# A change to a kernel

A Trainium2 kernel in Tile for eight cores. Each change is traced through the code before it is run; then its result is given, and at the end why.

## The inputs

From the reference program:

~~~python
D_MODEL = 1024
BATCH = 1
SEQ = 1024
DEPTH = 1
CHUNK = 64
EPS = 1e-6
CONV_CH = D_MODEL
CONV_WIDTH = 31
SGU_CH = D_MODEL
SGU_GROUPS = 8
SGU_GROUP_CH = SGU_CH // SGU_GROUPS
SGU_BLOCK = 128
IN_WIDTH = 2 * CONV_CH + 2 * SGU_CH + 2 * D_MODEL
PEER_HEADS = 8
PEER_N_KEYS = 128
PEER_N_EXPERTS = PEER_N_KEYS * PEER_N_KEYS
PEER_TOPK = 16
PEER_D_KEY = 256
PEER_D_HALF = PEER_D_KEY // 2
PEER_TOKEN_BLOCK = 128
kernel_name = "hybrid_conv_sgu_peer_adaln_block"
_drawn_inputs = setup_float32
def setup_float32(seed: int = 0) -> dict:
    key = jax.random.key(0)
    ks = jax.random.split(key, 24)
    f32 = jnp.float32
    L, D = DEPTH, D_MODEL
    def nrm(k, shape, scale):
        return jax.random.normal(k, shape, f32) * scale
    return {
        "x": nrm(ks[0], (BATCH, SEQ, D), 1.0),
        "c": nrm(ks[1], (BATCH, D), 1.0),
        "w_ada": nrm(ks[2], (L, D, 6 * D), 0.5 * D ** -0.5),
        "b_ada": nrm(ks[3], (L, 6 * D), 0.01),
        "g_norm1": 1.0 + nrm(ks[4], (L, D), 0.02),
        "w_in": nrm(ks[5], (L, D, IN_WIDTH), D ** -0.5),
        "conv_dw_w": nrm(ks[6], (L, CONV_WIDTH, CONV_CH), CONV_WIDTH ** -0.5),
        "conv_dw_b": nrm(ks[7], (L, CONV_CH), 0.01),
        "conv_ln_g": 1.0 + nrm(ks[8], (L, CONV_CH), 0.02),
        "conv_ln_b": nrm(ks[9], (L, CONV_CH), 0.01),
        "w_conv_out": nrm(ks[10], (L, CONV_CH, D), CONV_CH ** -0.5),
        "sgu_ln_g": 1.0 + nrm(ks[11], (L, SGU_CH), 0.02),
        "sgu_ln_b": nrm(ks[12], (L, SGU_CH), 0.01),
        "w_spatial": nrm(ks[13], (L, SGU_GROUPS, SGU_BLOCK, SGU_BLOCK), SGU_BLOCK ** -0.5),
        "b_spatial": 1.0 + nrm(ks[14], (L, SGU_GROUPS, SGU_BLOCK), 0.02),
        "w_sgu_out": nrm(ks[15], (L, SGU_CH, D), SGU_CH ** -0.5),
        "w_out": nrm(ks[16], (L, D, D), D ** -0.5),
        "g_norm2": 1.0 + nrm(ks[17], (L, D), 0.02),
        "w_query": nrm(ks[18], (L, D, PEER_HEADS * PEER_D_KEY), D ** -0.5),
        "sub_keys": nrm(ks[19], (L, PEER_HEADS, 2, PEER_N_KEYS, PEER_D_HALF), PEER_D_HALF ** -0.5),
        "expert_u": nrm(ks[20], (L, PEER_N_EXPERTS, D), D ** -0.5),
        "expert_v": nrm(ks[21], (L, PEER_N_EXPERTS, D), 1.0),
        "g_final": 1.0 + nrm(ks[22], (D,), 0.02),
    }
def setup_float32(seed=0):
    import zlib
    import numpy as np
    out = dict(_drawn_inputs(seed))
    spreads = {}
    factors = {'g_norm1': 3.98,
     'conv_dw_b': 64.0,
     'conv_ln_g': 200.0,
     'conv_ln_b': 200.0,
     'sgu_ln_g': 99.017,
     'sgu_ln_b': 200.0,
     'b_spatial': 85.835,
     'g_final': 22.046,
     'g_norm2': 46.895}
    for name, (base, spread) in spreads.items():
        noise = np.random.default_rng([zlib.crc32(name.encode()), seed]).standard_normal(out[name].shape)
        drawn = base * np.exp(spread * noise) if base else spread * noise
        out[name] = jnp.asarray(drawn.astype(out[name].dtype))
    for name, factor in factors.items():
        out[name] = (out[name] * factor).astype(out[name].dtype)
    return out
def setup_inputs():
    return {k: jnp.asarray(v).astype(jnp.bfloat16) for k, v in setup_float32(0).items()}
~~~

## The kernel

This version passes the check below. Parts that the changes do not touch are left out, as marked.

~~~python
from concourse import mybir
import concourse.bass as bass
from concourse.masks import make_identity
from concourse.kernels.custom_comms.mesh import tile_mesh_einops_device
BF = mybir.dt.bfloat16
F32 = mybir.dt.float32
U32 = mybir.dt.uint32
ALU = mybir.AluOpType
ACT = mybir.ActivationFunctionType
AX = mybir.AxisListType
EIGHT = ("core_a", "core_b", "hbm")
GROUPS = [list(range(8))]
EPS = 1e-6
DVE_TAPS = 17
ND = 96
NS = 32
STEPS = 32
PT = 48
GT = 7
GS = 10
SPANS = ((0, 48, 64), (48, 32, 0), (80, 16, 64), (96, 32, 32))
def input_shard_spec():
    return {
        "conv_dw_w": (None, None, EIGHT),
        "conv_dw_b": (None, EIGHT),
    }
def kernel(tc, ins, outs):
    nc = tc.nc
    V, S, T = nc.vector, nc.scalar, nc.tensor
    pid = nc.sync.partition_id()
    def a2a(out, in_, pattern):
        tile_mesh_einops_device(tc, out, in_, rearrange=pattern, replica_groups=GROUPS)
    def gather(out, in_, pattern):
        tile_mesh_einops_device(tc, out, in_, repeat=pattern, replica_groups=GROUPS)
    with tc.sbuf_pool(name="sb", bufs=1) as pool, tc.psum_pool(name="ps", bufs=1) as pp, \
            tc.manual_schedule(engines={mybir.EngineType.PE, mybir.EngineType.SP, mybir.EngineType.DVE, mybir.EngineType.Activation, mybir.EngineType.Pool}):
        def t2(shape, dtype=BF, name="t2"):
            return pool.tile(shape, dtype, name=name, tag="t2k", bufs=8)
        def t4(shape, dtype=F32, name="t4"):
            return pool.tile(shape, dtype, name=name, tag="t4k", bufs=4)
        def mm(shape, dtype=F32, name="mm"):
            return pp.tile(shape, dtype, name=name, tag="mm", bufs=6)
        def sm(shape, dtype=F32, name="sm"):
            return pp.tile(shape, dtype, name=name, tag="sm", bufs=2)
        def keep(shape, dtype, name):
            return pool.tile(shape, dtype, name=name)
# ... lines 47 to 59 left out
        def rsqrt(out, in_, scale=1.0):
            n, f = out.shape
            V.tensor_scalar(out=out, in0=in_, scalar1=scale, scalar2=EPS, op0=ALU.mult, op1=ALU.add)
            nc.gpsimd.tensor_tensor(out=out, in0=out, in1=mhalf[0:n, 0:f], op=ALU.pow)
        epsb = keep([128, 1], F32, "epsb")
        nc.gpsimd.memset(epsb[:], EPS)
        def rsqrt_act(out, in_):
            S.activation(out=out, in_=in_, func=ACT.Sqrt, bias=epsb[0:out.shape[0], :])
            V.reciprocal(out, out)
# ... lines 69 to 72 left out
        DEP = mybir.DependencyInfo(mybir.DependencyClass.Sync, mybir.DependencyReason.DATA)
        def load(out, in_, after=None):
            d = nc.sync.dma_start(out=out, in_=in_)
            if after is not None:
                tc.add_manual_dep(d.ins, after.ins.name, DEP, reason="keep the exchange's path free")
            if len(issued) >= 4:
                tc.add_manual_dep(d.ins, issued[-4].ins.name, DEP, reason="pace the loads")
            issued.append(d)
        def rows(eng, tile_, dst, ap, n):
            eng.dma_start(out=tile_[dst:dst + n, :], in_=ap.rearrange("o (r c) -> (o r) c", c=128))
        rows(nc.sync, cr, 0, ins["c"][:, :], 8)
        rows(S, br, 0, ins["g_norm1"][:, :], 8)
        xt = pool.tile([128, 8, 1024], BF, name="xt", tag="s16a")
        wada = pool.tile([128, 8, 768], BF, name="wada", tag="wada")
        wav = ins["w_ada"][0].rearrange("(k p) c -> p k c", p=128)
        win = pool.tile([128, 6, 8, 128], BF, name="win", tag="gr0")
        wiv = ins["w_in"][0].rearrange("(k p) (s g c) -> p s k g c", p=128, s=6, g=8)
        def load_x(i, eng_load):
            eng_load(xt[:, i, :], ins["x"][0, i * 128:(i + 1) * 128, :])
        def load_win(s_, eng_load):
            eng_load(win[:, s_], wiv[:, s_, :, bass.ds(pid, 1), :].rearrange("p k o c -> p k (o c)"))
        def plain(o, i):
            nc.sync.dma_start(out=o, in_=i)
# ... lines 96 to 106 left out
        UT = pool.tile([128, 8, 2048], BF, name="UT", tag="s32u")
        sgu = pool.tile([128, 8, 1024], BF, name="sgu", tag="s32q")
# ... lines 109 to 116 left out
        S.activation(out=th[:], in_=cv[:], func=ACT.Tanh, scale=0.5)
# ... lines 118 to 124 left out
        def stats(i, act):
            junk = UT[:, i, 0:1024]
            if act:
                S.activation(out=junk, in_=xt[:, i, :], func=ACT.Square, accum_out=ssq[:, i:i + 1])
            else:
                V.scalar_tensor_tensor(out=junk, in0=xt[:, i, :], scalar=1.0, in1=xt[:, i, :],
                                       op0=ALU.mult, op1=ALU.mult, accum_out=ssq[:, i:i + 1])
        def diag(qt):
            cl = slice(2 * qt, 2 * qt + 2)
            nc.gpsimd.tensor_scalar(out=rr[:, cl], in0=ssq[:, cl], scalar1=1.0 / 1024, scalar2=EPS, op0=ALU.mult, op1=ALU.add)
            nc.gpsimd.tensor_tensor(out=rr[:, cl], in0=rr[:, cl], in1=mhalf[:, 0:2], op=ALU.pow)
            for i in (2 * qt, 2 * qt + 1):
                nc.gpsimd.tensor_scalar(out=dr[:, i, :], in0=ident[:], scalar1=rr[:, i:i + 1], scalar2=None, op0=ALU.mult)
        nT = pool.tile([128, 8, 1024], BF, name="nT", tag="s16b")
        def xhat_mm(qt):
            res = []
            for h in range(4):
                ps = mm([128, 2, 256], name="xps")
                for k in (0, 1):
                    for i in range(2):
                        T.matmul(ps[:, k, i * 128:(i + 1) * 128], lhsT=xt[:, 2 * qt + i, (2 * h + k) * 128:(2 * h + k + 1) * 128],
                                 rhs=dr[:, 2 * qt + i, :], start=True, stop=True)
                res.append(ps)
            return res
        def xhat_out(qt, pss):
            for k in (0, 2, 1, 3, 4, 6, 5, 7):
                dst = nT[:, k, qt * 256:(qt + 1) * 256]
                ps = pss[k // 2][:, k % 2, :]
                if k // 2 % 2 == 0:
                    S.activation(out=dst, in_=ps, func=ACT.Identity, scale=sc1[:, k:k + 1], bias=modT[:, k:k + 1])
                else:
                    V.tensor_scalar(out=dst, in0=ps, scalar1=sc1[:, k:k + 1], scalar2=modT[:, k:k + 1],
                                    op0=ALU.mult, op1=ALU.add)
        modT = keep([128, 48], F32, "modT")
        modb = keep([128, 6], F32, "modb")
        def modulation(j0, nj):
            mps = sm([128, nj, 2], name="mps")
            for j in range(nj):
                for k in range(8):
                    T.matmul(mps[:, j, :], lhsT=wada[:, k, (j0 + j) * 128:(j0 + j + 1) * 128], rhs=c2[:, k, :],
                             start=(k == 0), stop=(k == 7))
            return mps
        def modulation_out(mps, j0, nj):
            ml = keep([128, nj], F32, "modl%d" % j0)
            V.tensor_reduce(out=ml[:], in_=mps[:], axis=AX.X, op=ALU.add)
            V.tensor_tensor(out=modb[:, j0:j0 + nj], in0=ml[:], in1=vc[:, 8 + j0:8 + j0 + nj], op=ALU.add)
        def modulation_send(j0, nj):
            gather(modT[:, 8 * j0:8 * (j0 + nj)].rearrange("p (r j) -> p r j", r=8), modb[:, j0:j0 + nj], "R p j -> S p R j")
        stats(0, True)
        stats(1, False)
        diag(0)
# ... lines 176 to 184 left out
        modulation_send(0, 2)
        load_win(1, load)
        load_x(5, load)
        load_win(0, load)
        load_x(6, load)
        load_x(7, load)
        stats(2, True)
        stats(3, False)
        diag(1)
        load(wada[:, :, 256:768], wav[:, :, bass.ds(pid * 512 + 2048, 512)])
        for s_ in (3, 2):
            load_win(s_, load)
        rows(nc.sync, vr, 32, ins["conv_ln_g"][:, :], 8)
        rows(nc.sync, vr, 40, ins["conv_ln_b"][:, :], 8)
        rows(nc.sync, vr, 48, ins["g_norm2"][:, :], 8)
        nc.sync.dma_start(out=vr[56:64, :], in_=ins["g_final"].rearrange("(r c) -> r c", c=128))
        load(wsr[:], ins["w_spatial"][0].rearrange("g i j -> i g j"))
        load(gB, ins["sgu_ln_g"][0:1, :].partition_broadcast(128))
        load(bB, ins["sgu_ln_b"][0:1, :].partition_broadcast(128))
        load(bsB, ins["b_spatial"].rearrange("o g i -> o (g i)").partition_broadcast(128))
        load(xo, ins["x"][0, bass.ds(pid * 128, 128), :])
        for s_ in (4, 5):
            load_win(s_, load)
        uring = pool.tile([128, 6, 1024], BF, name="uring", tag="wada")
        uraw = []
        euv = ins["expert_u"].rearrange("o (r i p) d -> (o r) i p d", r=8, p=128)
        def load_u(n):
            for i in range(len(uraw), min(len(uraw) + n, done_u[0] + 6, 16)):
                u_ = uring[:, i % 6, :]
                load(u_, euv[bass.ds(pid, 1), i].rearrange("o p d -> (o p) d"))
                uraw.append(u_)
        done_u = [0]
        def u_transposes(n, pick=lambda i: True, hold=False, get=None, between=()):
            between = list(between)
            held = []
            for i in range(done_u[0], min(done_u[0] + n, 16)):
                load_u(i + 1 - len(uraw) if i >= len(uraw) else 0)
                ps = (get or sm)([128, 8, 128], BF, name="ups")
                for k in range(8):
                    if between:
                        between.pop(0)()
                    T.transpose(ps[:, k, :], uraw[i][:, k * 128:(k + 1) * 128], ident[:])
                held.append((i, ps, pick(i)))
                if not hold:
                    u_out(held)
                    held = []
                done_u[0] += 1
            return held
        def u_out(held):
            for i, ps, act in held:
                if act:
                    S.activation(out=UT[:, :, i * 128:(i + 1) * 128], in_=ps[:], func=ACT.Copy)
                else:
                    V.tensor_copy(UT[:, :, i * 128:(i + 1) * 128], ps[:])
        wcs = pool.tile([128, 2, 8, 1024], BF, name="wcs", tag="s32w")
# ... lines 240 to 244 left out
        sc2 = keep([128, 8], F32, "sc2")
        zp = t4([128, 30 + 1024], BF, name="zp")
        V.memset(zp[:, 0:30], 0.0)
        def pT(s_, hf):
            ps = mm([128, 512], name="pps")
            for k in range(8):
                T.matmul(ps[:], lhsT=win[:, s_, k, :], rhs=nT[:, k, hf * 512:(hf + 1) * 512], start=(k == 0), stop=(k == 7))
            return ps
        def pq(s_, qt):
            ps = mm([128, 256], name="pq")
            for k in range(8):
                T.matmul(ps[:], lhsT=win[:, s_, k, :], rhs=nT[:, k, qt * 256:(qt + 1) * 256], start=(k == 0), stop=(k == 7))
            return ps
        def zgate(qt):
            pg = pq(1, qt)
            return pg
        def ztanh(pg):
            tg = t2([128, 256], F32, name="tg")
            S.activation(out=tg[:], in_=pg[:], func=ACT.Tanh, scale=0.5)
            return tg
        def zval(qt, tg):
            pv = pq(0, qt)
            V.scalar_tensor_tensor(out=zp[:, 30 + qt * 256:30 + (qt + 1) * 256], in0=tg[:], scalar=1.0, in1=pv[:],
                                   op0=ALU.add, op1=ALU.mult)
        acc = t4([128, 1024], F32, name="acc")
        first = 31 - DVE_TAPS
        def dve_taps(pairs):
            for hf, k in pairs:
                ah = acc[:, hf * 512:(hf + 1) * 512]
                src = zp[:, k + hf * 512:k + hf * 512 + 512]
                if k == first:
                    V.tensor_scalar(out=ah, in0=src, scalar1=dwh[:, k:k + 1], scalar2=dwb, op0=ALU.mult, op1=ALU.add)
                else:
                    V.scalar_tensor_tensor(out=ah, in0=src, scalar=dwh[:, k:k + 1], in1=ah, op0=ALU.mult, op1=ALU.add)
        xhat_out(0, early)
        def warm_up(n):
            spin = mm([128, 128], name="spin")
            for i in range(n):
                T.matmul(spin[:], lhsT=zero[:], rhs=ident[:], start=True, stop=True)
        warm_up(14)
        pg0 = zgate(0)
        early = xhat_mm(1)
        stats(4, True)
        tg0 = ztanh(pg0)
        stats(5, False)
# ... lines 290 to 292 left out
        pg1 = zgate(1)
        stats(6, True)
        stats(7, False)
        diag(3)
# ... lines 297 to 309 left out
        for q in range(8):
            load(wcs[:, 1, q:q + 1], wsv[:, q:q + 1])
        for q in range(8):
            load(wcs[:, 0, q:q + 1], wcv[:, q:q + 1])
        early = xhat_mm(3)
        pg2 = zgate(2)
# ... lines 316 to 337 left out
        S.activation(out=vt[:, 32:64], in_=vps2[:], func=ACT.Copy)
        nc.gpsimd.memset(wsr[0:64, :, 64:128], 0.0)
        vrx = t2([128, 8, 128], name="vrx")
        a2a(vrx[:], vs[:], "R p S f -> S p R f")
        us = t2([128, 8, 128], name="us")
        for hf in range(2):
            ps = pT(2, hf)
            S.activation(out=us[:].rearrange("p a b -> p (a b)")[:, hf * 512:(hf + 1) * 512], in_=ps[:], func=ACT.Copy)
        ur = t2([128, 8, 128], name="ur")
        a2a(ur[:], us[:], "R p S f -> S p R f")
        def conv_mm(hf):
            ps = mm([128, 512], name="cps")
            for k in range(first):
                T.matmul(ps[:], lhsT=dg[:, k, :], rhs=zp[:, k + hf * 512:k + hf * 512 + 512], start=(k == 0), stop=(k == first - 1))
            return ps
        zs = t2([128, 8, 128], name="zs")
        def conv_out(hf, ps):
            V.tensor_tensor(out=zs[:].rearrange("p a b -> p (a b)")[:, hf * 512:(hf + 1) * 512], in0=ps[:],
                            in1=acc[:, hf * 512:(hf + 1) * 512], op=ALU.add)
# ... lines 357 to 377 left out
        for g in range(8):
            T.transpose(wps[:, g, :], wsr[:, g, :], ident[:])
        wsT = t2([128, 8, 128], name="wsT")
        S.activation(out=wsT[:], in_=wps[:], func=ACT.Copy)
        xps = sm([128, 8, 128], BF, name="xops")
        for k in range(8):
            T.transpose(xps[:, k, :], xo[:, k * 128:(k + 1) * 128], ident[:])
        xoT = t2([128, 8, 128], name="xoT")
        S.activation(out=xoT[:], in_=xps[:], func=ACT.Copy)
        c1 = conv_mm(1)
        dve_taps(h1[len(h0):])
        conv_out(1, c1)
        V.tensor_scalar(out=g1h[:], in0=modT[:, 16:24], scalar1=0.5, scalar2=None, op0=ALU.mult)
        V.scalar_tensor_tensor(out=sc2[:], in0=modT[:, 32:40], scalar=1.0, in1=gn2, op0=ALU.add, op1=ALU.mult)
        zr = t2([128, 8, 128], name="zr")
        wo = pool.tile([128, 8, 1024], BF, name="wo", tag="s16a")
        wov = ins["w_out"][0].rearrange("(k p) c -> p k c", p=128)
        gs_ = pool.tile([128, 8, 2, 128], BF, name="gs_", tag="t4k", bufs=4)
        for s_ in (4, 5):
            for hf in range(2):
                ps = pT(s_, hf)
                S.activation(out=gs_[:, 4 * hf:4 * hf + 4, s_ - 4, :], in_=ps[:].rearrange("p (a b) -> p a b", a=4),
                             func=ACT.Tanh, scale=0.5)
            if s_ == 4:
                for q in range(8):
                    load(wo[:, q:q + 1], wov[:, q:q + 1])
        gr = pool.tile([128, 8, 2, 128], BF, name="gr", tag="t4k", bufs=4)
        a2a(zr[:], zs[:], "R p S f -> S p R f")
        a2a(gr[:].rearrange("p r s f -> p r (s f)"), gs_[:].rearrange("p r s f -> p r (s f)"), "R p S f -> S p R f")
        identf = keep([128, 128], F32, "identf")
        V.tensor_copy(identf[:], ident[:])
        gt = t2([128, 8, 128], name="gt")
        for q in range(2):
            ps = mm([128, 4, 128], name="mixps")
            for i in range(4):
                g = 4 * q + i
                T.matmul(ps[:, i, :], lhsT=vl[:, g * 128:(g + 1) * 128], rhs=wsT[:, g, :], start=True, stop=True)
            mx = t2([128, 4, 128], name="mx")
            V.tensor_tensor(out=mx[:], in0=ps[:], in1=bsB.rearrange("p (g i) -> p g i", g=8)[:, 4 * q:4 * q + 4, :], op=ALU.add)
            got_gt = V.tensor_tensor(out=gt[:, 4 * q:4 * q + 4, :], in0=mx[:], in1=ur[:, 4 * q:4 * q + 4, :], op=ALU.mult)
        u_transposes(2)
        held = u_transposes(1, hold=True)
        zq = t2([128, 8, 128], name="zq")
        S.activation(out=zq[:, 0:4, :], in_=zr[:, 0:4, :], func=ACT.Square)
        V.tensor_tensor(out=zq[:, 4:8, :], in0=zr[:, 4:8, :], in1=zr[:, 4:8, :], op=ALU.mult)
        u_out(held)
        S.activation(out=warm[:], in_=mhalf[:, 0:1], func=ACT.Silu)
        skr = t4([128, 16, 128], BF, name="skr")
        load(skr[:], ins["sub_keys"][0].rearrange("h p k d -> k (h p) d"), after=got_gt)
        load_u(3)
        wq = pool.tile([128, 8, 2048], BF, name="wq", tag="s32q")
        wqv = ins["w_query"][0].rearrange("(k p) c -> p k c", p=128)
        for q in range(3):
            load(wq[:, q], wqv[:, q])
        sps = mm([128, 2], name="sps")
        for k in range(8):
            T.matmul(sps[:, 0:1], lhsT=zr[:, k, :], rhs=ones[:, 0:1], start=(k == 0), stop=(k == 7))
        for k in range(8):
            T.matmul(sps[:, 1:2], lhsT=zq[:, k, :], rhs=ones[:, 0:1], start=(k == 0), stop=(k == 7))
        mu = keep([128, 2], F32, "mu")
        V.tensor_copy(mu[:], sps[:])
        var = keep([128, 1], F32, "var")
        V.scalar_tensor_tensor(out=var[:], in0=mu[:, 0:1], scalar=mu[:, 0:1], in1=mu[:, 1:2], op0=ALU.mult, op1=ALU.subtract)
        V.tensor_scalar(out=var[:], in0=var[:], scalar1=0.0, scalar2=None, op0=ALU.min)
        rs = keep([128, 1], F32, "rs")
        rsqrt(rs[:], var[:], -1.0)
        dz = t2([128, 2, 128], F32, name="dz")
        V.tensor_scalar(out=dz[:, 0, :], in0=identf[:], scalar1=mu[:, 0:1], scalar2=rs[:], op0=ALU.mult, op1=ALU.mult)
        S.activation(out=dz[:, 1, :], in_=identf[:], func=ACT.Copy, scale=rs[:])
        mb = t4([128, 8, 128], F32, name="mb")
        def proj(q, w, src):
            ps = mm([128, 4, 128], name="prj")
            for i in range(4):
                for k in range(8):
                    T.matmul(ps[:, i, :], lhsT=w[:, k, (4 * q + i) * 128:(4 * q + i + 1) * 128], rhs=src[:, k, :],
                             start=(k == 0), stop=(k == 7))
            return ps
        pb = [proj(0, wcs[:, 1], gt)]
        bps = mm([128, 2, 128], name="bps")
        T.matmul(bps[:], lhsT=onef[:], rhs=dz[:], start=True, stop=True)
        pb.append(proj(1, wcs[:, 1], gt))
        held = u_transposes(2, lambda i: False, hold=True)
        load_u(2)
        for q in range(3, 6):
            load(wq[:, q], wqv[:, q])
        zh = t4([128, 8, 128], F32, name="zh")
        z2 = t2([128, 8, 128], name="z2")
        for q in range(4):
            kk = slice(2 * q, 2 * q + 2)
            V.tensor_tensor(out=zh[:, kk, :], in0=zr[:, kk, :], in1=bps[:, 1:2, :].to_broadcast([128, 2, 128]), op=ALU.mult)
            V.tensor_tensor(out=zh[:, kk, :], in0=zh[:, kk, :], in1=bps[:, 0:1, :].to_broadcast([128, 2, 128]), op=ALU.subtract)
            for k in (2 * q, 2 * q + 1):
                S.activation(out=z2[:, k, :], in_=zh[:, k, :], func=ACT.Silu, scale=lng[:, k:k + 1], bias=lnb[:, k:k + 1])
        for q in range(2):
            V.scalar_tensor_tensor(out=mb[:, 4 * q:4 * q + 4, :], in0=gr[:, 4 * q:4 * q + 4, 1, :], scalar=1.0, in1=pb[q][:],
                                   op0=ALU.add, op1=ALU.mult)
        u_out(held)
        S.activation(out=warm[:], in_=onef[:, 0:1], func=ACT.Sqrt)
        mg = t2([128, 8, 128], name="mg")
        for q in range(2):
            ps = proj(q, wcs[:, 0], z2)
            tm = t2([128, 4, 128], F32, name="tm")
            V.scalar_tensor_tensor(out=tm[:], in0=gr[:, 4 * q:4 * q + 4, 0, :], scalar=1.0, in1=ps[:], op0=ALU.add, op1=ALU.mult)
            V.tensor_tensor(out=mg[:, 4 * q:4 * q + 4, :], in0=tm[:], in1=mb[:, 4 * q:4 * q + 4, :], op=ALU.add)
        skT = t4([128, 16, 128], BF, name="skT")
        for q in range(2):
            ps = sm([128, 8, 128], BF, name="skps")
            for i in range(8):
                T.transpose(ps[:, i, :], skr[:, 8 * q + i, :], ident[:])
            if q:
                V.tensor_copy(skT[:, 8:16, :], ps[:])
            else:
                S.activation(out=skT[:, 0:8, :], in_=ps[:], func=ACT.Copy)
        u_transposes(2, lambda i: i % 2 == 0)
        load_u(6)
        for q in range(6, 8):
            load(wq[:, q], wqv[:, q])
        hT = keep([128, 8, 128], F32, "hT")
        hq = t2([128, 8, 128], name="hq")
        for q in range(2):
            ps = proj(q, wo[:], mg)
            for i in range(4):
                k = 4 * q + i
                V.scalar_tensor_tensor(out=hT[:, k, :], in0=ps[:, i, :], scalar=g1h[:, k:k + 1], in1=xoT[:, k, :],
                                       op0=ALU.mult, op1=ALU.add)
                if q:
                    S.activation(out=hq[:, k, :], in_=hT[:, k, :], func=ACT.Square)
            if not q:
                S.activation(out=hq[:, 0:4, :], in_=hT[:, 0:4, :], func=ACT.Square)
        held = u_transposes(2, lambda i: i % 2 == 0, hold=True)
        warm_up(6)
        rps = mm([128, 1], name="rps")
        for k in range(8):
            T.matmul(rps[:], lhsT=hq[:, k, :], rhs=ones[:, 0:1], start=(k == 0), stop=(k == 7))
        warm_up(7)
        r2 = keep([128, 1], F32, "r2")
        rsqrt_act(r2[:], rps[:])
        S.activation(out=warm[:], in_=mhalf[:, 0:1], func=ACT.Gelu_apprx_tanh)
        more = u_transposes(1, hold=True, get=mm)
        warm_up(6)
        dn = t2([128, 128], F32, name="dn")
        V.tensor_scalar(out=dn[:], in0=identf[:], scalar1=r2[:], scalar2=None, op0=ALU.mult)
        nps = mm([128, 128], name="nps")
        T.matmul(nps[:], lhsT=onef[:], rhs=dn[:], start=True, stop=True)
        more += u_transposes(1, lambda i: False, hold=True, get=mm)
        warm_up(7)
        n2f = t4([128, 8, 128], F32, name="n2f")
        n2 = t2([128, 8, 128], name="n2")
        for q in range(4):
            kk = slice(2 * q, 2 * q + 2)
            V.tensor_tensor(out=n2f[:, kk, :], in0=hT[:, kk, :], in1=nps[:].unsqueeze(1).to_broadcast([128, 2, 128]), op=ALU.mult)
            for k in (2 * q, 2 * q + 1):
                if k not in (3, 5, 7):
                    S.activation(out=n2[:, k, :], in_=n2f[:, k, :], func=ACT.Identity, scale=sc2[:, k:k + 1], bias=modT[:, 24 + k:25 + k])
                else:
                    V.tensor_scalar(out=n2[:, k, :], in0=n2f[:, k, :], scalar1=sc2[:, k:k + 1], scalar2=modT[:, 24 + k:25 + k],
                                    op0=ALU.mult, op1=ALU.add)
        n2a = pool.tile([128, 8, 8, ND], BF, name="n2a", tag="s16b")
# ... lines 536 to 538 left out
        key = pool.tile([128, 16, 128], U32, name="key", tag="s16a")
        keyf = key[:].bitcast(F32)
        def scores(q, qT):
            ss = mm([128, 4, 128], name="scps")
            for i in range(4):
                T.matmul(ss[:, i, :], lhsT=qT[:, i, :], rhs=skT[:, 4 * q + i, :], start=True, stop=True)
            V.scalar_tensor_tensor(out=key[:, 4 * q:4 * q + 4, :], in0=ss[:].bitcast(U32), scalar=0xFFFFFF80,
                                   in1=jiota[:].unsqueeze(1).to_broadcast([128, 4, 128]),
# ... lines 547 to 554 left out
        topk = pool.tile([128, 2400], U32, name="topk", tag="gr0")
        used = [0]
        def carve(a, b, dtype):
            n = a * b
            ap = topk[:, used[0]:used[0] + n]
            used[0] += n
            if dtype != U32:
                ap = ap.bitcast(dtype)
            return ap.rearrange("p (a b) -> p a b", a=a)
        tv = carve(16, 16, F32)
        pend = None
        for q in range(4):
            ps = mm([128, 4, 128], name="qps")
            if q == 0:
                load_u(6)
                more += u_transposes(1, lambda i: False, hold=True, get=mm, between=[
                    lambda k=k, ps=ps: T.matmul(ps[:, 0, :], lhsT=wq[:, k, 0:128], rhs=n2[:, k, :], start=(k == 0), stop=(k == 7))
                    for k in range(8)])
                u_out(held)
                u_out(more)
            for i in range(1 if q == 0 else 0, 4):
                c = 4 * q + i
                for k in range(8):
                    T.matmul(ps[:, i, :], lhsT=wq[:, k, c * 128:(c + 1) * 128], rhs=n2[:, k, :], start=(k == 0), stop=(k == 7))
            if pend is not None:
                scores(q - 1, pend)
            qT = t2([128, 4, 128], name="qT")
            S.activation(out=qT[:], in_=ps[:], func=ACT.Copy)
            pend = qT
        Vt = pool.tile([128, 16, 1024], BF, name="Vt", tag="s32q")
        vv = ins["expert_v"].rearrange("o (r i p) d -> p (o r) i d", r=8, p=128)
        for q in range(8):
            load(Vt[:, 2 * q:2 * q + 2, :], vv[:, bass.ds(pid, 1), 2 * q:2 * q + 2, :].rearrange("p o i d -> p (o i) d"))
        ga_ = pool.tile([128, 16384], BF, name="ga_", tag="s32w")
        ga = ga_[:, 0:16 * 8 * ND].rearrange("p (i r t) -> p i r t", i=16, r=8)
        def phase_a(st):
            i, th_ = divmod(st, 2)
            ps = mm([128, 4, ND], name="aps")
            for k in range(8):
                T.matmul(ps[:], lhsT=UT[:, k, i * 128:(i + 1) * 128], rhs=n2a[:, 4 * th_:4 * th_ + 4, k, 0:ND],
                         start=(k == 0), stop=(k == 7))
            S.activation(out=ga[:, i, 4 * th_:4 * th_ + 4, :], in_=ps[:], func=ACT.Gelu_apprx_tanh)
        u_transposes(1)
        scores(3, pend)
        u_transposes(1)
        phase_a(0)
        n2r = t2([128, 8, 128], name="n2r")
        for st in range(1, GT):
            phase_a(st)
            if st < 3:
                u_transposes(1)
            if st in (2, 3):
                ps = mm([128, 4, 128], name="nrp")
                for i in range(4):
                    T.matmul(ps[:, i, :], lhsT=n2x[:, 4 * (st - 2) + i].rearrange("p j t -> p (j t)"), rhs=ident[:], start=True, stop=True)
                S.activation(out=n2r[:, 4 * (st - 2):4 * (st - 2) + 4, :], in_=ps[:], func=ACT.Copy)
        tvu = tv.bitcast(U32)
# ... lines 612 to 621 left out
        def candidates(out, first_, second, op):
            off = 0
            for a, nb in ((0, 16), (1, 8), (2, 5), (3, 4), (4, 3)):
                V.tensor_tensor(out=out[:, :, off:off + nb], in0=first_[:, :, a:a + 1].to_broadcast([128, 8, nb]),
                                in1=second[:, :, 0:nb], op=op)
                off += nb
            for a in (5, 6, 7):
                V.tensor_tensor(out=out[:, :, off:off + 2], in0=first_[:, :, a:a + 1].to_broadcast([128, 8, 2]),
                                in1=second[:, :, 0:2], op=op)
                off += 2
            V.tensor_tensor(out=out[:, :, off:off + 8], in0=first_[:, :, 8:16],
                            in1=second[:, :, 0:1].to_broadcast([128, 8, 8]), op=op)
# ... lines 634 to 659 left out
        S.activation(out=ex, in_=d2.bitcast(F32), func=ACT.Exp, bias=1.0)
# ... lines 661 to 674 left out
        iot = t2([128, 128, 8], name="iot")
        nc.gpsimd.iota(iot[:], pattern=[[1, 128], [0, 8]], base=0, channel_multiplier=0, allow_small_or_imprecise_dtypes=True)
        for st in range(GT, GS):
            phase_a(st)
        tps = sm([128, 3, 128], BF, name="tps")
        for i in range(3):
            T.transpose(tps[:, i, :], trio[:, i, :], ident[:])
        triT = keep([128, 3, 128], BF, "triT")
        sxp = mm([128, 3, STEPS], name="sxp")
        for j in range(4):
            T.matmul(sxp[:], lhsT=pick[:, j, :], rhs=trio[:].rearrange("p r (s j) -> p r s j", j=4)[:, :, :, j],
                     start=(j == 0), stop=(j == 3))
        sx = keep([128, 3, STEPS], F32, "sx")
        V.tensor_copy(sx[:], sxp[:])
        sidx = keep([128, STEPS], U32, "sidx")
        V.scalar_tensor_tensor(out=sidx[:], in0=sx[:, 0, :], scalar=128.0, in1=sx[:, 1, :], op0=ALU.mult, op1=ALU.add)
        V.tensor_copy(triT[:], tps[:])
        gt_early = pool.tile([128, 8192], BF, name="gt_early", tag="gr0")
        chunk_span = [p for p in range(3) for _ in range(SPANS[p][1] // 8)]
        def gate_view(ap, p):
            return ap.rearrange("p (r i t) -> p r i t", r=8, i=16)
        Gr = [gate_view(gt_early[:, 0:6144], 0), gate_view(ga_[:, 16 * 8 * ND:], 1), gate_view(gt_early[:, 6144:], 2)]
        Gsend = []
        gv = pool.tile([128, 8, 1024], BF, name="gv", tag="s16a")
        def send_g(p, dst):
            a2a(dst.rearrange("p r i t -> p r (i t)"), Gsend[p].rearrange("p (s i) t -> p s (i t)", s=8), "R p S f -> S p R f")
        def one_hots(ch):
            t0 = ch * 8
            oa = t2([128, 128, 8], name="oa")
            ob = t2([128, 128, 8], name="ob")
            def bc(r):
                return triT[:, r, t0:t0 + 8].unsqueeze(1).to_broadcast([128, 128, 8])
            V.tensor_tensor(out=oa[:], in0=iot[:], in1=bc(0), op=ALU.is_equal)
            V.tensor_tensor(out=ob[:], in0=iot[:], in1=bc(1), op=ALU.is_equal)
            V.tensor_tensor(out=ob[:], in0=ob[:], in1=bc(2), op=ALU.mult)
            return oa, ob
        def gate_chunk(ch, oa, ob):
            p = chunk_span[ch]
            t0, n, _ = SPANS[p]
            c0 = ch - t0 // 8
            if c0 == 0:
                if p == 0:
                    gw = pool.tile([128, 128, n], BF, name="gw", tag="wada")
                    Gsend.append(gw[:])
                else:
                    Gsend.append(gv[:, 4 * p - 4:4 * p - 4 + n // 8, :].rearrange("p a b -> p (a b)").rearrange("p (j t) -> p j t", t=n))
            for q in range(2):
                ps = mm([128, 4, 128], name="gps")
                for t in range(4):
                    T.matmul(ps[:, t, :], lhsT=ob[:, :, q * 4 + t], rhs=oa[:, :, q * 4 + t], start=True, stop=True)
                l0 = c0 * 8 + q * 4
                S.activation(out=Gsend[p][:, :, l0:l0 + 4], in_=ps[:].rearrange("p t j -> p j t"), func=ACT.Copy)
            if c0 == n // 8 - 1:
                send_g(p, Gr[p])
        def gate_mult(p, i):
            t0, n, _ = SPANS[p]
            V.tensor_tensor(out=ga[:, i, :, t0:t0 + n], in0=ga[:, i, :, t0:t0 + n],
                            in1=Gr[p][:, :, i, :], op=ALU.mult)
        def fetch(dst, table, st):
            nc.gpsimd.indirect_dma_start(out=dst, out_offset=None, in_=ins[table][0],
                                         in_offset=bass.IndirectOffsetOnAxis(ap=sidx[:, st:st + 1], axis=0))
        urows, nxt = {}, [0, 0, 0]
        dots = keep([128, STEPS], F32, "dots")
        hs = keep([128, STEPS], F32, "hs")
        hsel = keep([128, STEPS, NS], BF, "hsel")
        def fetch_u(n):
            for st in range(nxt[0], min(nxt[0] + n, STEPS)):
                if st % 2 == 0:
                    t_ = t4([128, 2, 1024], BF, name="urow")
                    urows[st], urows[st + 1] = t_[:, 0], t_[:, 1]
                fetch(urows[st], "expert_u", st)
                nxt[0] += 1
        hdone = [0]
        def dot(n, by_dve=False):
            for st in range(nxt[1], min(nxt[1] + n, STEPS)):
                r_ = urows.pop(st)
                if by_dve:
                    V.scalar_tensor_tensor(out=r_, in0=r_, scalar=1.0, in1=n2r[:].rearrange("p k c -> p (k c)"),
                                           op0=ALU.mult, op1=ALU.mult, accum_out=dots[:, st:st + 1])
                else:
                    V.tensor_tensor(out=r_, in0=r_, in1=n2r[:].rearrange("p k c -> p (k c)"), op=ALU.mult)
                    S.activation(out=r_, in_=r_, func=ACT.Copy, accum_out=dots[:, st:st + 1])
                nxt[1] += 1
                if st % 2:
                    fetch_u(2)
                if st % 4 == 1:
                    weigh(st // 4)
        def weigh(groups):
            if groups > hdone[0]:
                g = slice(4 * hdone[0], 4 * groups)
                n = g.stop - g.start
                hdone[0] = groups
                S.activation(out=hs[:, g], in_=dots[:, g], func=ACT.Gelu_apprx_tanh)
                V.tensor_tensor(out=hs[:, g], in0=hs[:, g], in1=sx[:, 2, g], op=ALU.mult)
                V.tensor_tensor(out=hsel[:, g, :], in0=sel[:].unsqueeze(1).to_broadcast([128, n, NS]),
                                in1=hs[:, g].unsqueeze(2).to_broadcast([128, n, NS]), op=ALU.mult)
        def vslot(st):
            return vslots[st % 24]
        def fetch_v(n):
            for st in range(nxt[2], min(nxt[2] + n, STEPS)):
                fetch(vslot(st), "expert_v", st)
                nxt[2] += 1
        NCH = ND // 8
        fetch_u(8)
        oh = {}
        for ch in range(2):
            oh[ch] = one_hots(ch)
        vslots = []
        chunk_at = {GS + 2 + ch * 20 // 12: ch for ch in range(NCH)}
        mults = list(range(16))
        for st in range(GS, 32):
            phase_a(st)
            if st in chunk_at:
                ch = chunk_at[st]
                gate_chunk(ch, *oh.pop(ch))
                if ch + 2 < NCH:
                    oh[ch + 2] = one_hots(ch + 2)
                if ch == 5:
                    vbuf2 = pool.tile([128, 6, 1024], BF, name="vbuf2", tag="wada")
                    vslots += [vbuf2[:, i, :] for i in range(6)] + [gv[:, i, :] for i in (6, 7)]
                if ch == 9:
                    vslots += [gv[:, i, :] for i in range(4)]
                if ch == 11:
                    vslots += [gv[:, i, :] for i in (4, 5)]
            if st >= GS + 2 and st % 7:
                dot(1, st % 3 == 0)
            if st > 21:
                fetch_v(1)
            if st > 19:
                while mults and mults[0] <= st // 2 - 2 and len(mults) > 2 * (31 - st):
                    gate_mult(0, mults.pop(0))
        for i in mults:
            gate_mult(0, i)
        post = pool.tile([128, 16384], BF, name="post", tag="s32u")
        vslots += [post[:, 6144 + i * 1024:7168 + i * 1024] for i in range(10)]
        yx = sm([128, 8, NS], name="yx")
        def sparse_v(c):
            if c == 0:
                T.matmul(yx[:], lhsT=zero[:], rhs=Vt[:, 0, 0:8 * NS], start=True, stop=False, skip_group_check=True)
            for st in range(4 * c, 4 * c + 4):
                for k in range(8):
                    T.matmul(yx[:, k, :], lhsT=vslot(st)[:, k * 128:(k + 1) * 128], rhs=hsel[:, st, :],
                             start=False, stop=(st == STEPS - 1), skip_group_check=True)
        fin_state = {}
        fin_all = pool.tile([128, 1024], BF, name="fin_all")
        fa_all = pool.tile([128, 8, 1024], BF, name="fa_all", tag="s16b")
        def ysend(p, k0, nk):
            t0, n, _ = SPANS[p]
            o = t0 * 64 + k0 * 8 * n
            return post[:, o:o + nk * 8 * n].rearrange("p (s k t) -> p s k t", s=8, k=nk)
        def exchange(p, k0, nk):
            n = SPANS[p][1]
            yr = t4([128, 2048], BF, name="yr")[:, 0:8 * nk * n].rearrange("p (r k t) -> p r k t", r=8, k=nk)
            a2a(yr.rearrange("p r k t -> p r (k t)"), ysend(p, k0, nk).rearrange("p s k t -> p s (k t)"), "R p S f -> S p R f")
            return yr
        def residual(p, src, k0, nk):
            t0, n, _ = SPANS[p]
            ks = slice(k0, k0 + nk)
            bc = [128, nk, n]
            if p not in fin_state:
                fin_state[p] = (pool.tile([128, 8, PT], BF, name="hg", bufs=2)[:, :, 0:n], pool.tile([128, 8, PT], BF, name="fq", bufs=2)[:, :, 0:n])
            hg, fq = fin_state[p]
            xs = t2([128, 512], F32, name="xs")[:, 0:nk * n].rearrange("p (k t) -> p k t", k=nk)
            got = None
            if p < 3:
                got = V.tensor_reduce(out=xs, in_=src.rearrange("p r k t -> p k t r"), axis=AX.X, op=ALU.add)
                src = xs
            V.tensor_tensor(out=xs, in0=src, in1=modT[:, 40 + k0:40 + k0 + nk].unsqueeze(2).to_broadcast(bc), op=ALU.mult)
            V.tensor_tensor(out=xs, in0=xs, in1=hT[:, ks, t0:t0 + n], op=ALU.add)
            S.activation(out=fq[:, ks, :], in_=xs, func=ACT.Square)
            V.tensor_tensor(out=hg[:, ks, :], in0=xs, in1=gfin[:, ks].unsqueeze(2).to_broadcast(bc), op=ALU.mult)
            return got
        def norm(p):
            hg, fq = fin_state[p]
            n = SPANS[p][1]
            fps = mm([n, 1], name="fps")
            for k in range(8):
                T.matmul(fps[:], lhsT=fq[:, k, :], rhs=ones[:, 0:1], start=(k == 0), stop=(k == 7))
            fr = pool.tile([PT, 1], F32, name="fr", bufs=2)[0:n]
            rsqrt_act(fr, fps[:])
            oa_, ob_ = mm([n, 5, 128], BF, name="ops_"), mm([n, 3, 128], BF, name="ops_")
            for k in range(8):
                T.transpose(oa_[:, k, :] if k < 5 else ob_[:, k - 5, :], hg[:, k, :], ident[:])
            fin_state[p] = (oa_, ob_, fr)
        def finish(p):
            oa_, ob_, fr = fin_state[p]
            t0, n, base = SPANS[p]
            fin, fa = fin_all[base:base + n], fa_all[base:base + n]
            V.tensor_scalar(out=fin[:, 0:640], in0=oa_[:].rearrange("p k d -> p (k d)"), scalar1=fr, scalar2=None, op0=ALU.mult)
            S.activation(out=fin[:, 640:1024], in_=ob_[:].rearrange("p k d -> p (k d)"), func=ACT.Copy, scale=fr)
            gather(fa, fin, "R p f -> S p R f")
        def store(p, after=None):
            t0, n, base = SPANS[p]
            d = nc.sync.dma_start(out=outs[0][0].rearrange("(r t) d -> t r d", r=8)[t0:t0 + n], in_=fa_all[base:base + n])
            if after is not None:
                tc.add_manual_dep(d.ins, after.ins.name, DEP, reason="keep the exchange's path free")
        def v_step(p, k, nk):
            t0, n, _ = SPANS[p]
            ps = mm([128, 8, n], name="yps")
            for i in range(16):
                T.matmul(ps[:], lhsT=Vt[:, i, k * 128:(k + 1) * 128], rhs=ga[:, i, :, t0:t0 + n], start=(i == 0), stop=(i == 15))
            S.activation(out=ysend(p, k // nk * nk, nk)[:, :, k % nk, :], in_=ps[:], func=ACT.Copy)
            if p < 2:
                gate_mult(p + 1, 2 * k)
                gate_mult(p + 1, 2 * k + 1)
        for k in range(8):
            v_step(0, k, 4)
            dot(2, k % 2 == 0)
            fetch_v(1 if k < 4 else 2)
            if k in (3, 5, 7):
                sparse_v((k - 3) // 2)
            if k == 4:
                residual(0, exchange(0, 0, 4), 0, 4)
        weigh(STEPS // 4)
        S.activation(out=warm[:], in_=onef[:, 0:1], func=ACT.Sqrt)
        fetch_v(2)
        for k in range(8):
            v_step(1, k, 4)
            if k == 0:
                yr = exchange(0, 4, 4)
            if k in (0, 2, 3, 5, 6):
                sparse_v((0, 2, 3, 5, 6).index(k) + 3)
            fetch_v((2, 2, 2, 2, 2, 2, 2, 2)[k])
            if k == 1:
                residual(0, yr, 4, 4)
            if k == 4:
                norm(0)
                finish(0)
                store(0)
                yr = exchange(1, 0, 4)
        residual(3, yx[:], 0, 8)
        residual(1, yr, 0, 4)
        yr = exchange(1, 4, 4)
        for k in range(8):
            v_step(2, k, 4)
            if k == 0:
                norm(3)
                finish(3)
                store(3)
                residual(1, yr, 4, 4)
            if k == 3:
                yr = exchange(2, 0, 4)
            if k == 4:
                norm(1)
                finish(1)
                residual(2, yr, 0, 4)
        yr = exchange(2, 4, 4)
        got = residual(2, yr, 4, 4)
        store(1, got)
        norm(2)
# ... lines 925 to 927 left out
~~~

## The check

Each version is built for the chip and then run in the instruction-level simulator with its race detector on. The run must end, and the outputs must be finite and agree with the reference within bounds. A version can fail by a data race, a semaphore race, a deadlock, NaN or inf, wrong values, a read of memory that it has not written, or a refusal by the build. The simulator fills memory that was never written with NaN and refuses most reads of bytes that still belong to an earlier tile. Tile gives a tile its slot at its first write; tiles of one tag take their slots in the order in which the code first writes them, while other ready work may be reordered; a deadlock over slots is found when the kernel is built. The race detector takes semaphore waits and drains, with what follows from them, as order. Queue order serves between TensorE's matmuls and transposes, except in the row-tile case below; on another engine it does not order a compute instruction's write after an earlier compute instruction's read, whatever the distance. It also counts as data races, when nothing orders them, two engines on one PSUM bank and 32-partition quadrant, reads included; two matmuls from different row tiles of one tiling mode into one bank and quadrant; and two Pool instructions in which different Q7 cores both read or both write the same 16 partitions, the cores being counted from each operand's start partition. A wait on an engine's compute instruction covers its earlier compute instructions. Most reads of SBUF or PSUM bytes last written under another tensor's name are refused, padding included.

## Change 1, to the kernel above

~~~diff
--- before.py
+++ after.py
@@ -11,7 +11,7 @@
 EIGHT = ("core_a", "core_b", "hbm")
 GROUPS = [list(range(8))]
 EPS = 1e-6
-DVE_TAPS = 17
+DVE_TAPS = 15
 ND = 96
 NS = 32
 STEPS = 32
@@ -393,17 +393,16 @@
         wo = pool.tile([128, 8, 1024], BF, name="wo", tag="s16a")
         wov = ins["w_out"][0].rearrange("(k p) c -> p k c", p=128)
         gs_ = pool.tile([128, 8, 2, 128], BF, name="gs_", tag="t4k", bufs=4)
-        for s_ in (4, 5):
+        def gates(s_):
             for hf in range(2):
                 ps = pT(s_, hf)
                 S.activation(out=gs_[:, 4 * hf:4 * hf + 4, s_ - 4, :], in_=ps[:].rearrange("p (a b) -> p a b", a=4),
                              func=ACT.Tanh, scale=0.5)
-            if s_ == 4:
-                for q in range(8):
-                    load(wo[:, q:q + 1], wov[:, q:q + 1])
+        gates(4)
+        for q in range(8):
+            load(wo[:, q:q + 1], wov[:, q:q + 1])
         gr = pool.tile([128, 8, 2, 128], BF, name="gr", tag="t4k", bufs=4)
         a2a(zr[:], zs[:], "R p S f -> S p R f")
-        a2a(gr[:].rearrange("p r s f -> p r (s f)"), gs_[:].rearrange("p r s f -> p r (s f)"), "R p S f -> S p R f")
         identf = keep([128, 128], F32, "identf")
         V.tensor_copy(identf[:], ident[:])
         gt = t2([128, 8, 128], name="gt")
@@ -415,12 +414,11 @@
             mx = t2([128, 4, 128], name="mx")
             V.tensor_tensor(out=mx[:], in0=ps[:], in1=bsB.rearrange("p (g i) -> p g i", g=8)[:, 4 * q:4 * q + 4, :], op=ALU.add)
             got_gt = V.tensor_tensor(out=gt[:, 4 * q:4 * q + 4, :], in0=mx[:], in1=ur[:, 4 * q:4 * q + 4, :], op=ALU.mult)
-        u_transposes(2)
-        held = u_transposes(1, hold=True)
+        gates(5)
+        a2a(gr[:].rearrange("p r s f -> p r (s f)"), gs_[:].rearrange("p r s f -> p r (s f)"), "R p S f -> S p R f")
         zq = t2([128, 8, 128], name="zq")
         S.activation(out=zq[:, 0:4, :], in_=zr[:, 0:4, :], func=ACT.Square)
         V.tensor_tensor(out=zq[:, 4:8, :], in0=zr[:, 4:8, :], in1=zr[:, 4:8, :], op=ALU.mult)
-        u_out(held)
         S.activation(out=warm[:], in_=mhalf[:, 0:1], func=ACT.Silu)
         skr = t4([128, 16, 128], BF, name="skr")
         load(skr[:], ins["sub_keys"][0].rearrange("h p k d -> k (h p) d"), after=got_gt)
@@ -434,6 +432,7 @@
             T.matmul(sps[:, 0:1], lhsT=zr[:, k, :], rhs=ones[:, 0:1], start=(k == 0), stop=(k == 7))
         for k in range(8):
             T.matmul(sps[:, 1:2], lhsT=zq[:, k, :], rhs=ones[:, 0:1], start=(k == 0), stop=(k == 7))
+        held = u_transposes(2, hold=True)
         mu = keep([128, 2], F32, "mu")
         V.tensor_copy(mu[:], sps[:])
         var = keep([128, 1], F32, "var")
@@ -444,6 +443,7 @@
         dz = t2([128, 2, 128], F32, name="dz")
         V.tensor_scalar(out=dz[:, 0, :], in0=identf[:], scalar1=mu[:, 0:1], scalar2=rs[:], op0=ALU.mult, op1=ALU.mult)
         S.activation(out=dz[:, 1, :], in_=identf[:], func=ACT.Copy, scale=rs[:])
+        u_out(held)
         mb = t4([128, 8, 128], F32, name="mb")
         def proj(q, w, src):
             ps = mm([128, 4, 128], name="prj")
@@ -453,6 +453,7 @@
                              start=(k == 0), stop=(k == 7))
             return ps
         pb = [proj(0, wcs[:, 1], gt)]
+        u_transposes(1)
         bps = mm([128, 2, 128], name="bps")
         T.matmul(bps[:], lhsT=onef[:], rhs=dz[:], start=True, stop=True)
         pb.append(proj(1, wcs[:, 1], gt))
@@ -514,7 +515,7 @@
         rsqrt_act(r2[:], rps[:])
         S.activation(out=warm[:], in_=mhalf[:, 0:1], func=ACT.Gelu_apprx_tanh)
         more = u_transposes(1, hold=True, get=mm)
-        warm_up(6)
+        warm_up(3)
         dn = t2([128, 128], F32, name="dn")
         V.tensor_scalar(out=dn[:], in0=identf[:], scalar1=r2[:], scalar2=None, op0=ALU.mult)
         nps = mm([128, 128], name="nps")
@@ -757,7 +758,7 @@
                 nxt[1] += 1
                 if st % 2:
                     fetch_u(2)
-                if st % 4 == 1:
+                if st % 4 == 3:
                     weigh(st // 4)
         def weigh(groups):
             if groups > hdone[0]:
@@ -796,7 +797,7 @@
                     vslots += [gv[:, i, :] for i in range(4)]
                 if ch == 11:
                     vslots += [gv[:, i, :] for i in (4, 5)]
-            if st >= GS + 2 and st % 7:
+            if st >= GS + 2 and st not in (14, 21, 25, 27, 28):
                 dot(1, st % 3 == 0)
             if st > 21:
                 fetch_v(1)
@@ -879,7 +880,7 @@
                 gate_mult(p + 1, 2 * k + 1)
         for k in range(8):
             v_step(0, k, 4)
-            dot(2, k % 2 == 0)
+            dot(2 if k < 7 else STEPS, k % 2 == 0)
             fetch_v(1 if k < 4 else 2)
             if k in (3, 5, 7):
                 sparse_v((k - 3) // 2)
~~~

### Trace

1. The diff, hunk by hunk.
 - `DVE_TAPS` 17 to 15: `first` goes from 14 to 16, which moves two taps from `dve_taps` to `conv_mm` (`dg`, `zp`, `acc`).
 - `gates(s_)`: `gates(4)` and the `wo` loads stay in place. The `gr` exchange leaves its place.
 - `gates(5)` and the `gr` exchange now follow the `gt` loop. The U blocks 0 to 2 (tag "sm", `UT`) leave.
 - `held = u_transposes(2, hold=True)` after `sps`; `u_out(held)` after `dz`; `u_transposes(1)` after the first `proj`.
 - `warm_up(6)` becomes `warm_up(3)`.
 - `weigh` is called at `st % 4 == 3`.
 - The phase loop skips `dot` at 14, 21, 25, 27, 28 (`urows`, tag "t4k").
 - The last trip of the `v_step(0, ...)` loop runs `dot(STEPS)`.

2. Taps. `conv_mm` now runs k = 0..15 with `stop=(k == first - 1)`, and `dve_taps` seeds at `k == first`, so 16 + 15 = 31 taps. The bounds in the slice `k + hf * 512` stay inside `zp`, whose width is 1054: 30 + 512 + 512. The lists `h0`, `h1` and the building of `dg` are left out, so whether they follow `first` cannot be read. Two more [128, 128] BF taps would be 512 bytes a partition.

3. Gates. Does the `gr` exchange read an unwritten half of `gs_`? Both calls, `gates(4)` and `gates(5)`, stand before it and each fills `gs_[:, 4 * hf:4 * hf + 4, s_ - 4, :]` for both halves. The exchange precedes the first reader of `gr`, the `mb` operation. In tag "t4k" the printed order `gs_`, `gr`, `skr` is unchanged, and no instruction between `gates(4)` and `gates(5)` waits for `gr`. The `pT(5, hf)` tiles use the six "mm" buffers, and each is drained by the activation right behind it.

4. U blocks. "sm" has two slots. The held blocks 0 and 1 take both, after `wps` and `xops` have been copied out. Block 2 in `u_transposes(1)` needs a slot; `u_out(held)` stands before it on ScalarE. That copy sits behind `dz[:, 1, :]`, which needs `rs`, then `mu`, then `sps`, whose matmuls precede the held transposes on TensorE. So no cycle forms there. Blocks 3 and 4 then wait on the copies of 1 and 2, both already issued.

5. U loads. At `load_u(3)`, `done_u` is now 0 rather than 3, so the cap `done_u[0] + 6` gives 6. Blocks 0, 1, 2 are covered by it. At `load_u(2)`, five blocks are done, and blocks 3 and 4 were covered. If six had been loaded, blocks 6 and 7 follow there, enough for blocks 5 and 6 next. Where a block is missing, `load_u(i + 1 - len(uraw) ...)` loads it before its transpose. Total blocks stay 16: three, as before, plus the unchanged later calls.

6. `warm_up(3)` only shortens a run of matmuls into `spin`, which nothing reads. Values are unaffected.

7. `weigh`. New calls at st = 3, 7, 11, ... give groups 0, 1, 2, ...: st=7 weighs group 0, st=31 gives `weigh(7)`. The call `weigh(STEPS // 4)` after the loop does group 7. Does `sparse_v` read `hsel` too early? In the loop it takes c = 0, 1, 2 at k = 3, 5, 7, so it needs `weigh(1)`, `weigh(2)`, `weigh(3)`, that is st = 7, 11, 15. The counts of step 8 put st=15 in trip k=0. Each of these is written before it is read.

8. `dot` counts. The loop over `st` reaches the test from 12 to 31: 20 values. Old exclusions 14, 21, 28 left 17 dots. Now five are excluded, leaving 15, steps 0 to 14. Then two per trip of k: after k=0, 17; k=1, 19; k=2, 21; k=3, 23; k=4, 25; k=5, 27; k=6, 29; at k=7 the remaining three, 29, 30 and 31. All 32 dots run, so no value is lost.

9. The slots of "t4k" (`bufs=4`). `fetch_u(8)` allocates pairs 0 to 3, one [128, 2, 1024] BF tile per two steps, filling all four slots. Each odd step 2j+1 calls `fetch_u(2)`, which allocates pair j+4. Step 23 (j=11) allocates pair 15, holding steps 30 and 31, the last. Pair j+4 can start once pair j is through, so four pairs are always in use until then.

10. Trip k=4. `dot(2, True)` handles steps 23 and 24. Step 23 finishes pair 11, and `fetch_u(2)` gives its slot to pair 15. Live now: pair 12 (24 done, 25 still to be read), 13, 14 and 15. All four slots are taken. Next in the same trip: `if k == 4: residual(0, exchange(0, 0, 4), 0, 4)`. `exchange` allocates `yr = t4([128, 2048], BF, name="yr")` from the same tag, first written by the `a2a`. Is a slot free? The earliest release is pair 12's, and that needs `dot` on step 25.

11. Where is step 25? In trip k=5, as `dot(2, False)`: `V.tensor_tensor(out=r_, ...)` on VectorE, then `S.activation(...)`. Ahead of it on VectorE stands `residual`'s `V.tensor_reduce(out=xs, in_=src...)`, reading `yr`. The kernel's `tc.manual_schedule(engines={...})` lists DVE, so the written order stands there and the reduction cannot be passed; the Trainium skill's PSUM page gives VectorE's queue as strict FIFO. The chain: reduction waits for `yr`'s data; `yr`'s write waits for pair 12's slot; pair 12's release waits for step 25's dot; step 25 waits behind the reduction. That is a cycle.

12. Could another slot open? Pairs 13 to 15 are read only by steps 26 to 31, later still on VectorE. The other users of the tag, such as `skT`, `n2f` and `zh`, were finished with before, since four `urow` pairs already occupy all slots. With the old counts, 17 + 10 = 27 dots were through at k=4, so steps 24 and 25 were both done and pair 12's slot was free for `yr`. Two fewer dots in the phase loop remove exactly that. The catch-up `dot(2 if k < 7 else STEPS, ...)` comes three trips too late.

13. Forecast. The cycle of steps 9 to 12 holds on every schedule and is a slot deadlock, met while the kernel is built, before any race or value check. The left-out tap lists are an unread place. The moved U blocks, gates and `weigh` close. The kernel is expected to fail by deadlock, with `yr` in `exchange(0, 0, 4)` waiting for the `urow` tile of steps 24 and 25.

Verdict before the run: it deadlocks (chance of passing: 4 in 100).

### Result

The version deadlocked.

~~~text
concourse.bass_interp.DeadlockException: Deadlock detected!
Tile yr_2626 (needed by I-2628, InstRemoteDMABroadcastHostgenTriggerAnt from custom_comms/mesh.py::135) is waiting for a slot of tag 't4k' of pool 'sb' (bufs=4); all of that tag's slots are held by urow_2474, urow_2507, urow_2543, urow_2609.
If the tiles on a line above must be live at the same time, raise bufs= for their tag or give some of them another tag.
Core 0, ins I-2629, InstRegisterAlu from custom_comms/mesh.py::135 deadlocked waiting for instruction I-2628, InstRemoteDMABroadcastHostgenTriggerAnt from custom_comms/mesh.py::135 to start in instruction I-2629
Core 0, ins I-2631, InstRemoteDMABroadcastHostgenTriggerAnt from custom_comms/mesh.py::144 deadlocked waiting for instruction I-2628, InstRemoteDMABroadcastHostgenTriggerAnt from custom_comms/mesh.py::135 to complete in instruction I-2631
Core 0, ins I-2631, InstRemoteDMABroadcastHostgenTriggerAnt from custom_comms/mesh.py::144 deadlocked waiting for instruction I-2629, InstRegisterAlu from custom_comms/mesh.py::135 to start in instruction I-2631
Core 0, ins I-2632, InstRemoteWaitInc from custom_comms/mesh.py::156 deadlocked waiting for instruction I-2631, InstRemoteDMABroadcastHostgenTriggerAnt from custom_comms/mesh.py::144 to complete in instruction I-2632
Core 0, ins I-2632, InstRemoteWaitInc from custom_comms/mesh.py::156 deadlocked waiting for instruction I-2628, InstRemoteDMABroadcastHostgenTriggerAnt from custom_comms/mesh.py::135 to start in instruction I-2632
Core 0, ins I-2636, InstTensorReduce from kernel.py::841 deadlocked waiting for instruction I-2632, InstRemoteWaitInc from custom_comms/mesh.py::156 to complete in instruction I-2636
Core 0, ins I-2637, InstTensorTensor from kernel.py::843 deadlocked waiting for instruction I-2636, InstTensorReduce from kernel.py::841 to complete in instruction I-2637
[cut]
~~~

## Trying a fix

Steps 10 to 12 found it: `yr_2626` waits on "t4k", whose four slots hold the four urow tiles, and the reduction I-2636 stands ahead of step 25's dot. Trip k=4 must run one dot more before `exchange(0, 0, 4)`; raising the count there keeps the phase loop's new skips.

~~~diff
--- before.py
+++ after.py
@@ -881,5 +881,5 @@
         for k in range(8):
             v_step(0, k, 4)
-            dot(2 if k < 7 else STEPS, k % 2 == 0)
+            dot(STEPS if k == 7 else 3 if k == 4 else 2, k % 2 == 0)
             fetch_v(1 if k < 4 else 2)
             if k in (3, 5, 7):
~~~

Dots done are 15, then 17, 19, 21, 23 and 26 after trip k=4, so steps 24 and 25 are read and their slot passes to `yr`. Step 25 fetches nothing, since step 23 fetched the last pair. Trips 5 to 7 finish 28, 30 and 32, before the next exchange. `weigh` still precedes each `sparse_v`. What remains is the moved U blocks and the left-out tap lists, where a hidden second fault could show. Chance of passing: 86 in 100.

The patched version passed the check.

The patched version passed, so no slot cycle and no other fault that the check finds is left; it was not run on a chip. The patch cures the fault for the check and keeps the five skipped trips. It gives up part of the spread: trip k=4 runs three dots, and the exchange's write waits for step 25's dot, with no dot to spare. Taking one value out of the skip list would also give 26 dots.

## Why change 1 failed

The rule that decides the case: a tag of four slots serves a fifth tile only after the last use of one of the four, and under `manual_schedule` that use cannot pass an instruction written before it on its engine, if that engine is listed. Before the change two things protected `exchange(0, 0, 4)`: 17 dots in the phase loop, and two in each trip through k == 4, one more than it needed.

On a chip. The build stops while the instructions are being ordered, so no program exists and nothing reaches a chip.

The trace in hindsight. The forecast was right. Steps 8 to 12 decided it: the counts 15 and 25, the last pair fetched at step 23 and the old total of 27 all recount correctly, and the message bears out the holders and the waiting reduction.

Step 2 left `h0`, `h1` and the building of `dg` unread, and step 5 is conditional on how many U blocks were loaded earlier, which is not printed. The first result left both untested, since the build stopped first; the patched version keeps those lines unchanged and passed, so they hold no fault that the check finds. No second fault showed.

To carry over. When a change delays the consumers of a ring of tiles, count which tiles are still live at each later request for the same tag, and check whether the instruction that would free one stands, on its in-order engine, behind an instruction that waits, directly or through others, for the tile being requested.
